# A change to a kernel

A Trainium2 kernel in raw Bass. Each change is traced through the code before it is run; then its result is given, and at the end why.

## The inputs

From the reference program:

~~~python
D_MODEL = 1024
BATCH = 1
SEQ = 512
DEPTH = 1
DEC_BATCH = 8
DEC_SEQ = 1
PAST_LEN = 4096
PAGE_SIZE = 128
HEAD_DIM = 64
NSA_HEADS = 8
NSA_KV_HEADS = 2
NSA_GROUP = NSA_HEADS // NSA_KV_HEADS
NSA_WIDTH = NSA_HEADS * HEAD_DIM
CMP_BLOCK = 32
CMP_STRIDE = 16
CMP_UNITS = CMP_BLOCK // CMP_STRIDE
SEL_BLOCK = 64
N_SELECT = 16
WINDOW = 512
DIFF_HEADS = 8
DIFF_QK_DIM = 32
DIFF_V_DIM = 2 * DIFF_QK_DIM
DIFF_WIDTH = DIFF_HEADS * DIFF_V_DIM
MIX_WIDTH = NSA_WIDTH + DIFF_WIDTH
KV_COLS = 2 * NSA_KV_HEADS * HEAD_DIM
DIFF_QK_COLS = DIFF_HEADS * 2 * DIFF_QK_DIM
PROJ_COLS = NSA_WIDTH + 3 * KV_COLS + 3 * NSA_HEADS + NSA_WIDTH + 2 * DIFF_QK_COLS + 2 * DIFF_WIDTH
ROPE_THETA = 500000.0
ROT_FRACTION = 4
Q_BLOCK = 128
NSA_Q_BLOCK = 64
NORM_EPS = 1e-6
NEG_INF = -1e30
FORCE_SCORE = 1e9
kernel_name = 'hymba_nsa_diffattn_decode_step'
~~~

The reference program's inputs, by name, type and shape:

~~~text
x_prompt: float32 [1, 512, 1024]
x_sample: float32 [8, 1, 1024]
cache_nsa_cmp_kv: float32 [1, 320, 128, 2, 2, 64]
cache_nsa_sel_kv: float32 [1, 320, 128, 2, 2, 64]
cache_diff_k: float32 [1, 320, 128, 8, 2, 32]
cache_diff_v: float32 [1, 320, 128, 8, 64]
state_nsa_win_kv: float32 [1, 8, 512, 2, 2, 64]
page_table: int32 [8, 32]
norm_w: float32 [1, 1024]
w_in: float32 [1, 1024, 3864]
nsa_q_norm: float32 [1, 64]
nsa_kc_norm: float32 [1, 64]
nsa_ks_norm: float32 [1, 64]
nsa_kw_norm: float32 [1, 64]
cmp_pos_k: float32 [1, 32, 64]
cmp_w1_k: float32 [1, 32, 64, 64]
cmp_w2_k: float32 [1, 64, 64]
cmp_pos_v: float32 [1, 32, 64]
cmp_w1_v: float32 [1, 32, 64, 64]
cmp_w2_v: float32 [1, 64, 64]
diff_q_norm: float32 [1, 32]
diff_k_norm: float32 [1, 32]
lambda_q1: float32 [1, 32]
lambda_k1: float32 [1, 32]
lambda_q2: float32 [1, 32]
lambda_k2: float32 [1, 32]
diff_out_norm: float32 [1, 64]
w_out: float32 [1, 1024, 1024]
~~~

## The kernel

This version passes the check below. Parts that the changes do not touch are left out, as marked.

~~~python
import numpy as np
import concourse.bass as bass
from concourse import mybir
from contextlib import ExitStack
F32 = mybir.dt.float32
I32 = mybir.dt.int32
ALU = mybir.AluOpType
ACT = mybir.ActivationFunctionType
AX = mybir.AxisListType
P = 128
D_MODEL, SEQ, DEC = 1024, 512, 8
PAST, PAGE, N_POOL = 4096, 128, 320
PAGES = PAST // PAGE
HD, NH, NKV, GRP = 64, 8, 2, 4
DH, DQ, DV = 8, 32, 64
KC = D_MODEL // P
TILES = SEQ // P
CHUNK, NCHUNK = 512, 8
COLS = CHUNK * NCHUNK
LP = 8
UNITS = PAST // 16
# ... lines 22 to 25 left out
N_TOP = 13
SP_SLOTS = 8
# ... lines 28 to 31 left out
C_QD, C_KD, C_QN = 0, 512, 1024
C_KS, C_KW, C_VS, C_VW = 1536, 1664, 1792, 1920
C_KVC, C_G, C_PAD, C_ZN, C_ZD, C_VD = 2048, 2304, 2328, 2560, 3072, 3584
N_NORM32, N_NORM64 = 32, 12
N_STAT = N_NORM32 + N_NORM64
CONST_COLS = {}
# ... lines 38 to 61 left out
    row = np.arange(P)
# ... lines 63 to 75 left out
    of, bg = row // 16, row % 16
# ... lines 77 to 79 left out
    add = np.where(cand < N_CAND, 2 * ((cand + 1) % 2) + (bg % 2)[:, None], 0)
# ... lines 81 to 85 left out
    at, cols = 0, []
# ... lines 87 to 91 left out
    return np.ascontiguousarray(np.concatenate(cols, axis=1))
def laid_out(x):
# ... lines 94 to 105 left out
    w_out = x["w_out"][0]
    w_out = np.concatenate([by_rgd(w_out[:512].T).T, w_out[512:]], axis=0)
# ... lines 108 to 119 left out
    pages_bg = np.repeat(np.concatenate([by_block, fixed], axis=2), NKV, axis=1).reshape(P, 11)
    dk = x["cache_diff_k"][0].reshape(n_pool, PAGE, 4, P)
    win = x["state_nsa_win_kv"][0]
# ... lines 123 to 130 stand in the diff
        "x_t": f(xs.T.reshape(KC, P, SEQ + DEC).transpose(1, 0, 2)),
        "w_in": f(w.reshape(KC, P, NCHUNK, CHUNK).transpose(2, 1, 0, 3).reshape(NCHUNK, P, KC * CHUNK)),
        "w_out": f(w_out.reshape(KC, P, D_MODEL).transpose(1, 0, 2)),
# ... lines 134 to 146 left out
def program(nc, src, dst):
    ctx = ExitStack()
    with ctx:
# ... lines 150 to 154 left out
        params = sb("params", [P, 512])
        norm_w = sb("norm_w", [P, KC + 1])
        att = sb("att", [P, 64])
# ... lines 158 to 163 left out
        bias = sb("bias", [P, 2, 2])
# ... lines 165 to 168 left out
        sample = sb("sample", [DEC, COLS])
        o_parts = sb("o_parts", [P, 3, DEC, GRP])
        o_diff = sb("o_diff", [P, 4, DEC])
# ... lines 172 to 176 left out
        proj = sb("proj", [P, TILES, COLS])
        ring = sb("ring", [P, 16384])
        wide = sb("wide", [P, 4104])
# ... lines 180 to 182 left out
        banks = ctx.enter_context(nc.psum_tensor("banks", [P, 8, 512], F32))
        xt_flat = xt[:, :, :].rearrange("p k n -> p (k n)")
        def const(name):
            at, n = CONST_COLS[name]
            return consts[:, at:at + n]
        d_weights, own_rows, own_weights = work[:, 0:64], work[:, 64:72], work[:, 72:80]
        lam_work = work[:, 80:144]
        ident = const("ident")
# ... lines 191 to 218 left out
        own = xn[:, 1024:1088].rearrange("p (j g) -> p j g", g=8)
# ... lines 220 to 240 left out
        c_max, neg_rs, eps_col, out_norm = att[:, 16:48], att[:, 48:52], att[:, 52:53], norm_w[:, KC:KC + 1]
# ... lines 242 to 246 left out
        def p_turned_d(h):
            return xt_flat[:, 1024 * h:1024 * h + 1024].rearrange("p (k n) -> p k n", k=TILES)
        def p_vc_block(r):
# ... lines 250 to 258 stand in the diff
        sel_rows = (work[:, 0:64], picked[:, 0:64])
        w_out = ring[:, 8192:16384].rearrange("p (k n) -> p k n", k=KC)
        x_again = ring[:, 0:4096].rearrange("p (t n) -> p t n", t=TILES)
        x_new_again = ring[0:DEC, 4096:5120]
        new_o_t = xt_flat[:, 0:64].rearrange("p (k n) -> p k n", k=KC)
        S = {}
        def s(name):
            if name not in S:
                S[name] = sem(name)
            return S[name]
# ... lines 269 to 276 left out
            return ap.unsqueeze(at).broadcast_to(list(ap.shape[:at]) + [n] + list(ap.shape[at:]))
        CHUNKS = NCHUNK
        FIRST_BANKS = (3, 4, 6, 7)
# ... lines 280 to 287 stand in the diff
        def turn_number(name):
            return TURNS.index(name)
        def turn_home(name):
# ... lines 291 to 294 left out
            return C_PAD - C_KVC if c == C_KVC // CHUNK else CHUNK
        def w_turn(c):
            return f"w_in{c % 2}", 16 * ((c + 1) // 2)
# ... lines 298 to 306 stand in the diff
            return 2 * (j // 4) + (0, 0, 1, 2)[j % 4]
        STEPS = {"sel_tensor": ("sel_scored", "sel_max_turned", "sel_max_back", "sel_summed", "sel_probs_turned", "sel_valued", "sel_out"),
                 "sel_vector": ("sel_placed", "sel_row_max", "sel_max_paired", "sel_max_neg", "sel_probs", "sel_probs_kept", "sel_values_kept", "sel_out_kept"),
# ... lines 310 to 315 left out
        def sel_step(n, name):
            return n * next(len(at) for at in STEPS.values() if name in at) + step(name)
        def page_dmas(eng, kind, cache, at, to, done):
            _, numbers = nc.values_load_multi_w_load_instructions(
# ... lines 320 to 324 left out
        def load_cmp(eng, kind, b, first=0, last=PAGES // 4):
# ... lines 326 to 331 left out
        def sel_ranked(eng, kind, q, first, last, done="sel_in"):
            _, blocks = nc.values_load_multi_w_load_instructions(
                ids[0:1, bass.ds(N_TOP * q + first - SEL_FIRST, last - first)], engines=[kind], min_val=0, max_val=N_POOL * 4 - 1,
                skip_runtime_bounds_check_because="the DMA checks its own address")
            for n, at in zip(range(first, last), blocks):
                eng.dma_start(sel_kv[64 * (n % 2):64 * (n % 2) + 64, q % 8, n // 2, :],
                              src["sel_cache"][bass.ds(at, 1), :, :].rearrange("o k n -> (o k) n")).then_inc(s(done), 16)
        def sel_fixed(eng, kind, b, done="sel_in"):
            halves = src["sel_cache"][:, :, :].rearrange("(a h g) k n -> a h k g n", h=2, g=2)
            for t in range(2):
                _, (at,) = nc.values_load_multi_w_load_instructions(
                    pages[0:1, bass.ds(b * PAGES + (PAGES - 1) * t, 1)], engines=[kind], min_val=0, max_val=N_POOL - 1,
                    skip_runtime_bounds_check_because="the DMA checks its own address")
# ... lines 345 to 351 stand in the diff
            def load_w(c):
                sp.dma_start(w_ring[:, c % 2, :, 0:width(c)], src["w_in"][c, :, :].rearrange("p (k n) -> p k n", k=KC)[:, :, 0:width(c)]
# ... lines 354 to 364 left out
            sp.dma_start(norm_w[:, :], src["norm_w"][:, :]).then_inc(s("norm_w_in"), 16)
# ... lines 366 to 422 left out
            for v in range(64):
                if v == 4:
                    sp.wait_ge(s("proj_ready"), 28)
                    sp.wait_ge(s("new_proj_ready"), 7)
                    for b in range(2):
                        sel_fixed(sp, mybir.EngineType.SP, b)
                    for q in range(4):
                        sel_load(q)
# ... lines 431 to 450 stand in the diff
            sp.wait_ge(s("p_dv_stored"), 16)
            sp.wait_ge(s("s_stored"), 16 * 7)
            sp.wait_ge(s("stored"), 16 * (1 + TILES + 1))
        @block.tensor
        def _(pe):
            mm, tr = nc.tensor.matmul, nc.tensor.transpose
# ... lines 457 to 524 left out
                    own = bass.AP(tensor=consts, offset=CONST_COLS["ident"][0] + 4 * g,
                                  ap=[[consts.shape[1], P], [40, 4], [1, GRP]])
# ... lines 527 to 741 left out
            def v_step(v):
                b, st = v // 8, v % 8
                pe.wait_ge(s(f"page_in{st % 4}"), 64 * (K_STEPS // 4 + 2 * b + st // 4 + 1))
                if st == 0 and b > 0:
                    pe.wait_ge(s("v_added"), b)
                for i in range(4):
                    last = mm(banks[32 * i:32 * i + 32, 7, :], probs_t[:, 4 * st + i, 32 * (b // 4):32 * (b // 4) + 32],
                              k_ring[:, st % 4, i, :], start=st == 0, stop=st == 7, tile_position=(0, 32 * i))
                last.then_inc(s("v_used"), 1)
# ... lines 751 to 776 left out
            def turn(j):
                r, tp, t, kind, n = duo(j)
# ... lines 779 to 785 left out
                for c in range(2):
                    if kind < 2 and c == 1:
                        break
                    for k in range(t + 1):
# ... lines 790 to 796 stand in the diff
                    pe.wait_ge(s("win_vector"), step("win_read"))
                if m > 0:
                    pe.wait_ge(s("pv_d_kept"), m)
                    pe.wait_ge(s("pv_n_kept"), m)
# ... lines 801 to 814 left out
                for g in range(2):
                    last = mm(banks[64 * g:64 * g + 64, 6, 256:512].rearrange("p (t n) -> p t n", t=2), p_vc_block(r)[:, 64 * g:64 * g + 64],
# ... lines 817 to 831 stand in the diff
                pe.wait_ge(s("pv_n_kept"), SEL_AT[n] // 8)
                for q in (0, 4, 1, 5, 2, 6, 3, 7):
                    last = mm(banks[32 * (q // 4):32 * (q // 4) + 32, 6, :], q_sel[:, 8 * n + q, :], sel_kv[:, q, :, 0:64],
                              start=q % 4 == 0, stop=q % 4 == 3, tile_position=(0, 32 * (q // 4)))
                last.then_inc(s("sel_tensor"), 1)
            def sel_turn_max(n):
                pe.wait_ge(s("sel_vector"), sel_step(n, "sel_row_max"))
                mm(banks[64:65, 6, 0:64], small[0:64, 0:1], ident[0:64, 0:64], start=True, stop=True,
                   tile_position=(0, 64)).then_inc(s("sel_tensor"), 1)
            def sel_turn_back(n):
                pe.wait_ge(s("sel_vector"), sel_step(n, "sel_max_paired"))
                mm(banks[64:128, 6, 64:65], sel_line[0:1, 0:64], ones[0:1, 0:1], start=True, stop=True,
                   tile_position=(0, 64)).then_inc(s("sel_tensor"), 1)
            def sel_sums(n):
                pe.wait_ge(s("sel_exps"), n + 1)
                mm(banks[64:128, 6, 72:73], const("pair")[0:64, 0:64], small[0:64, 2:3], start=True, stop=True,
                   tile_position=(0, 64)).then_inc(s("sel_tensor"), 1)
# ... lines 849 to 852 left out
                last.then_inc(s("sel_tensor"), 1)
            def sel_values(n):
# ... lines 855 to 861 left out
                last.then_inc(s("sel_tensor"), 1)
            def sel_turn_out(n):
                pe.wait_ge(s("sel_vector"), sel_step(n, "sel_values_kept"))
                for qh in range(2):
                    for g in range(2):
                        own = bass.AP(tensor=consts, offset=CONST_COLS["ident"][0] + 36 * g + 16 * qh,
# ... lines 868 to 870 left out
                last.then_inc(s("sel_tensor"), 1)
            for j in range(DUOS + 4):
                for n in range(2):
                    if j == SEL_AT[n] + 5:
# ... lines 875 to 880 stand in the diff
                        last = turn_own(win_rows, banks[:, 6, 256:288], half)
# ... lines 882 to 898 stand in the diff
                    if j == SEL_AT[n] + 1:
                        sel_turn_max(n)
                    if j == SEL_AT[n] + 2:
                        sel_turn_back(n)
                    if j == SEL_AT[n] + 3:
                        sel_sums(n)
                    if j == SEL_AT[n] + 4:
# ... lines 906 to 958 stand in the diff
            A = nc.scalar.activation
            act.wait_ge(s("x_tok_in"), 32)
# ... lines 961 to 963 left out
            A(x_new, x_new, ACT.Square, accum_out=x_rs[0:DEC, TILES:TILES + 1]).then_inc(s("x_squared"), 1)
            act.wait_ge(s("x_means"), 1)
            A(x_rs[:, :], x_rs[:, :], ACT.Sqrt).then_inc(s("x_roots"), 1)
            def keep_tile(n):
# ... lines 968 to 971 left out
                of = banks[:, FIRST_BANKS[t] if c == 0 else 3 + n % 2, 0:width(c)]
# ... lines 973 to 1123 left out
            def exps(j):
                r, tp, t, kind, n = duo(j)
# ... lines 1126 to 1132 left out
            def scale_first(j):
                r, tp, t, kind, n = duo(j)
                act.wait_ge(s("weighed"), nsa_rounds(j))
                e0 = e_slot(j, 0)[:, 0:n]
                A(e0, e0, ACT.Copy, scale=row_sum[:, j % 4, 0:1]).then_inc(s("scaled_first"), 1)
            def keep_b0(j):
                r, tp, t, kind, n = duo(j)
                act.wait_ge(s("turned_p"), j + 1)
                to = p_turned_d(0) if kind == 0 else p_turned_n[:, 2 * (kind - 2), :, :]
                A(to[:, 0:t + 1, P * (t % 2):P * (t % 2) + P], banks[:, 4, 0:n].rearrange("p (k n) -> p k n", n=P),
# ... lines 1143 to 1151 stand in the diff
                if 1 <= j < DUOS + 1 and (j - 1) % 4 >= 2:
                    scale_first(j - 1)
                if 2 <= j < DUOS + 2 and j % 4 != 3:
# ... lines 1155 to 1179 stand in the diff
            chain = Chain(dve, "vector_steps")
            L = chain.link
            def rotate(x, table, half, heads, rows, t1, t2):
# ... lines 1183 to 1189 left out
            HEADS = ((0, 16, DQ, Q_SCALE_D, ((0, 16, 0),)), (16, 16, DQ, None, ((0, 16, 32),)),
                     (32, 8, HD, Q_SCALE_N, ((0, 8, 64),)), (40, 4, HD, None, ((0, 2, 128), (2, 2, 192))))
            def heads_of(of, c):
                at, n, d, _, _ = HEADS[c]
                return of[:, c * CHUNK:c * CHUNK + n * d].rearrange("p (h d) -> p h d", d=d)
            def mean_squares(of, st, c, tmp):
                at, n, d, _, _ = HEADS[c]
# ... lines 1197 to 1270 left out
            V.tensor_reduce(small[:, 56:58], lam_work.rearrange("p (a d) -> p a d", a=2), AX.X, ALU.add).then_inc(s("lam_dots"), 1)
# ... lines 1272 to 1555 left out
            def keep_b1(j):
                r, tp, t, kind, n = duo(j)
                dve.wait_ge(s("turned_p"), j + 1)
                to = p_turned_d(1) if kind == 1 else p_turned_n[:, 2 * (kind - 2) + 1, :, :]
# ... lines 1560 to 1586 stand in the diff
                dve.wait_ge(s("sel_in"), 16 * (SEL_EARLY + SEL_SHARED * n))
                dve.wait_ge(s("sel_pool_in"), 16 * (SEL_DMAS * (n + 1) - SEL_EARLY - SEL_SHARED * n))
                dve.wait_ge(s("sel_cleared"), n + 1)
                for g in range(2):
                    to = sel_kv[64:128, :, SP_SLOTS - 1, 0].rearrange("p (b h) -> p h b", h=2)[:, g, :]
                    last = V.tensor_copy(to, k_new[64 * g:64 * g + 64, 4, 4 * n:4 * n + 4])
                last.then_inc(s("sel_vector"), 1)
            def sel_max(n):
                dve.wait_ge(s("sel_tensor"), sel_step(n, "sel_scored"))
# ... lines 1596 to 1598 left out
            def sel_pair(n):
                dve.wait_ge(s("sel_tensor"), sel_step(n, "sel_max_turned"))
# ... lines 1601 to 1606 left out
                dve.wait_ge(s("sel_tensor"), sel_step(n, "sel_max_back"))
                V.tensor_scalar(small[0:64, 1:2], banks[64:128, 6, 64:65], -1.0, None, ALU.mult).then_inc(s("sel_vector"), 1)
            def sel_scale(n):
                dve.wait_ge(s("sel_tensor"), sel_step(n, "sel_summed"))
                L(V.reciprocal(small[0:64, 3:4], banks[64:128, 6, 72:73]))
                V.tensor_scalar(p_sel, p_sel, small[0:64, 3:4], None, ALU.mult).then_inc(s("sel_vector"), 1)
            def sel_keep_probs(n):
                dve.wait_ge(s("sel_tensor"), sel_step(n, "sel_probs_turned"))
                for par in range(2):
                    of = banks[0:64, 6, :].rearrange("p (m q t r) -> p t m q r", m=SP_SLOTS, t=2, r=GRP)[:, par, :, :, :]
                    last = V.tensor_copy(p_sel_t[64 * par:64 * par + 64, :, :].rearrange("p m (q r) -> p m q r", r=GRP), of)
                last.then_inc(s("sel_vector"), 1)
            def sel_keep_values(n):
                dve.wait_ge(s("sel_tensor"), sel_step(n, "sel_valued"))
                V.tensor_copy(sel_rows[0], banks[:, 6, 128:192])
                V.tensor_copy(sel_rows[1], banks[:, 6, 192:256]).then_inc(s("sel_vector"), 1)
            def sel_keep_out(n):
                dve.wait_ge(s("sel_tensor"), sel_step(n, "sel_out"))
# ... lines 1625 to 1629 left out
            L(V.tensor_reduce(own_b, const("diag").rearrange("p (b h) -> p b h", b=4), AX.X, ALU.max))
            for j in range(DUOS + 4):
# ... lines 1632 to 1652 stand in the diff
                    if j == SEL_AT[n]:
                        sel_max(n)
# ... lines 1655 to 1661 left out
                        sel_keep_probs(n)
                    if j == SEL_AT[n] + 5:
# ... lines 1664 to 1693 stand in the diff
            L(V.tensor_tensor(d_new, d_new, out_stats.unsqueeze(2).broadcast_to([DEC, DH, DV]), ALU.mult))
# ... lines 1695 to 1721 stand in the diff
            pool.dma_start(dst["s_dk"][:, :], sample[:, C_KD:C_KD + 512]).then_inc(s("s_stored"), 16)
            for c, at in ((0, C_KS), (P, C_VS)):
                pool.dma_start(dst["s_sel"][:, c:c + P], sample[:, at:at + P]).then_inc(s("s_stored"), 16)
            for c, at in ((0, C_KW), (P, C_VW)):
                pool.dma_start(dst["s_win"][:, SEQ - 1, c:c + P], sample[:, at:at + P]).then_inc(s("s_stored"), 16)
            pool.wait_ge(s("kc_normed"), 1)
            pool.dma_start(w1_again, src["w1"][:, :, :, :, :].rearrange("p k h l e -> p (k h) (l e)")).then_inc(s("w1_again_in"), 16)
            pool.wait_ge(s("normed"), 4)
            for name, k_cols, v_cols in (("p_sel", C_KS, C_VS), ("p_win", C_KW, C_VW)):
                for c, at in ((0, k_cols), (P, v_cols)):
                    pool.dma_start(dst[name][:, c:c + P].rearrange("(t p) n -> p t n", p=P), proj[:, :, at:at + P]).then_inc(s("p_ks_stored"), 16)
            pool.wait_ge(s("proj_kept"), 20)
            pool.dma_start(dst["p_cmp"][:, :].rearrange("(t p) n -> p t n", p=P), proj[:, :, C_KVC:C_KVC + 256]).then_inc(s("p_cmp_stored"), 16)
            pool.wait_ge(s("new_proj_used"), 5)
            pool.dma_start(dst["s_cmp"][:, :], sample[:, C_KVC:C_KVC + 256]).then_inc(s("s_stored"), 16)
            pool.wait_ge(s("ranked"), 1)
            pool.wait_ge(s("cmp_tensor"), step("cmp_out"))
            pool.dma_start(win_kt, src["win_kt"][:, :, :]).then_inc(s("win_in"), 16)
            pool.wait_ge(s("win_tensor"), step("win_scored"))
            pool.dma_start(win_v, src["win_v"][:, :, :, :]).then_inc(s("win_in"), 16)
            pool.wait_ge(s("win_in"), 32)
            for b in range(DEC):
                pool.dma_start(win_v[0:1, b, 0, :], sample[b:b + 1, C_VW:C_VW + P]).then_inc(s("win_new_in"), 16)
            pool.wait_ge(s("proj_ready"), 32)
            pool.wait_ge(s("proj_kept"), 32)
            pool.dma_start(dst["p_dv"][:, :].rearrange("(t p) n -> p t n", p=P), proj[:, :, C_VD:C_VD + 512]).then_inc(s("p_dv_stored"), 16)
            pool.wait_ge(s("new_proj_used"), 8)
            pool.dma_start(dst["s_dv"][:, :], sample[:, C_VD:C_VD + 512]).then_inc(s("s_stored"), 16)
            pool.wait_ge(s("pages_in"), 16)
            pool.wait_ge(s("index_ready"), 1)
            for n in range(2):
                if n == 1:
# ... lines 1754 to 1761 stand in the diff
                pool.wait_ge(s("sel_cleared"), n + 1)
                for b in range(4):
# ... lines 1764 to 1767 left out
_OUTS = {"y_p": (SEQ, D_MODEL), "y_s": (DEC, D_MODEL), "p_cmp": (SEQ, 256), "p_sel": (SEQ, 256), "p_win": (SEQ, 256),
         "p_dk": (SEQ, 512), "p_dv": (SEQ, 512), "s_cmp": (DEC, 256), "s_sel": (DEC, 256), "s_win": (DEC, SEQ, 256),
         "s_dk": (DEC, 512), "s_dv": (DEC, 512)}
def build(nc, arrays):
    src = {k: nc.dram_tensor(f"in_{k}", a.shape, mybir.dt.from_np(a.dtype), kind="ExternalInput").ap() for k, a in arrays.items()}
    dst = {k: nc.dram_tensor(f"out_{k}", shape, F32, kind="ExternalOutput").ap() for k, shape in _OUTS.items()}
# ... lines 1774 to 1788 left out
~~~

## The check

Each version is built for the chip and then run in the instruction-level simulator with its race detector on. The run must end, and the outputs must be finite and agree with the reference within bounds. A version can fail by a data race, a semaphore race, a deadlock, NaN or inf, wrong values, a read of memory that it has not written, or a refusal by the build. The simulator fills memory that was never written with NaN and refuses most reads of bytes that still belong to an earlier tile.

## Change 1, to the kernel above

~~~diff
--- before.py
+++ after.py
@@ -123,8 +123,11 @@
     row = [x["diff_q_norm"][0], x["diff_k_norm"][0], x["nsa_q_norm"][0], x["nsa_ks_norm"][0], x["nsa_kw_norm"][0],
            x["nsa_kc_norm"][0], x["diff_out_norm"][0], x["lambda_q1"][0], x["lambda_k1"][0], x["lambda_q2"][0],
            x["lambda_k2"][0]]
+    heads = z((GRP, 32, 2, 64), np.float32)
+    heads[:, 0, 0], heads[:, 16, 1] = 1.0, 1.0
     return {
         "consts": const_table(),
+        "heads": f(heads.reshape(P, P)),
         "params": f(np.concatenate(row)[None, :]),
         "norm_w": f(np.concatenate([x["norm_w"][0].reshape(KC, P).T, np.tile(x["diff_out_norm"][0], 2)[:, None]], axis=1)),
         "x_nat": f(xs),
@@ -250,9 +253,12 @@
             return proj[:, r, C_PAD + 8:C_PAD + 8 + P]
         def z_t(k):
             return proj[:, :, C_ZN + P * k:C_ZN + P * k + P]
-        def root(r):
-            return wide[:, 512 * r:512 * r + 512]
-        v_own, own_b = xt_flat[:, 2048:2560], att[:, 53:57]
+        def squares(r):
+            return xt_flat[:, 3072 + 256 * r:3072 + 256 * r + 256]
+        def v_own(half):
+            return xt_flat[:, 2048 + 512 * half:2048 + 512 * half + 512]
+        own_b, out_scale, head_rows = att[:, 53:57], squares(0), params[:, 384:512]
+        head_cols = const("blk64")[:, 48:80]
         p_sel = q_nsa[0:64, :, :].rearrange("p b n -> p (b n)")
         p_sel_t = spread[:, :].rearrange("p (m n) -> p m n", m=SP_SLOTS)
         sel_line = work[0:1, 80:144]
@@ -280,8 +286,9 @@
         K_STEPS, K_TURN, K_LATE = 64, 6, (3, 2, 2)
         V_EARLY = 4
         DUOS, SETS = 64, 8
-        SEL_AT = (20, 52)
-        PICK_AT = (29, 61)
+        SEL_AT = (12, 36)
+        PICK_AT, NORM_AT, Y_AT = 65, 44, (52, 55, 60, 63)
+        V_NONE, V_MORE = (15, 33, 36, 39, 42, 44, 47, 50), (54, 57, 59, 62)
         TURNS = ["qd0", "qd1", "qd2", "qd3", "kc0", "kc1", "kc2", "kc3", "kd0", "kd1", "kv0", "kv1", "kd2", "kd3",
                  "qn0", "qn1", "qn2", "qn3", "ks", "kw", "z0", "z1", "z2", "z3", "z4", "z5", "z6", "z7"]
         N_TURNS = len(TURNS)
@@ -298,9 +305,19 @@
         def late_k(i):
             before = K_TURN * 6 + sum(K_LATE[n % 3] for n in range(min(i, 12)))
             return range(before, before + (K_LATE[i % 3] if i < 12 else 0))
+        def of_set(m):
+            return m % GRP, 1 - m // GRP
         def duo(j):
-            r, tp, t, kind = j // 16, (j // 8) % 2, 2 * ((j // 8) % 2) + (j % 8) // 4, j % 4
-            return r, tp, t, kind, P * (t + 1)
+            r, tp = of_set(j // 8)
+            t = 2 * tp + (j % 8) // 4
+            return r, tp, t, j % 4, P * (t + 1)
+        def spread_at(half, r):
+            return banks[:, 4 + r // 2 if half else 6, 256 * (r % 2):256 * (r % 2) + 256]
+        V_ROUNDS = [j for j in range(DUOS) for _ in range(int(j not in V_NONE) + int(j in V_MORE))]
+        def v_steps(j):
+            return [V_EARLY + n for n, at in enumerate(V_ROUNDS) if at == j]
+        def y_steps(j):
+            return [n for p, at in enumerate(Y_AT) for n in range(KC * p, KC * p + KC) if at + (n % KC) // 3 == j]
         def copies_before(j, b):
             return 3 * (j // 4) + ((0, 1, 1, 2), (0, 0, 1, 2))[b][j % 4]
         def nsa_rounds(j):
@@ -345,7 +362,8 @@
                 eng.dma_start(sel_kv[64 * t:64 * t + 64, 2 * (b % 4):2 * (b % 4) + 2, 0, :],
                               halves[bass.ds(at, 1), t, :, :, :].rearrange("o k g n -> (o k) g n")).then_inc(s(done), 16)
         SEL_FIRST, SEL_LAST = 2, 2 + N_TOP
-        SEL_DMAS, SEL_EARLY, SEL_SHARED = 4 * 2 + 8 * N_TOP, 2 * 2 + 4 * N_TOP, 2 * N_TOP
+        SEL_DMAS, SEL_EARLY, SEL_SHARED = 4 * 2 + 8 * N_TOP, 2 * 2 + 5 * N_TOP, 3 * N_TOP
+        SEL_MORE, W_OUT_AT = 25, V_EARLY + next(v for v in range(64) if v >= V_EARLY and V_ROUNDS[v - V_EARLY] > SEL_AT[1] + 4)
         block = ctx.enter_context(nc.Block())
         @block.sync
         def _(sp):
@@ -431,20 +449,29 @@
                 if v == 8:
                     sp.wait_ge(s("proj_ready"), 32)
                     sp.wait_ge(s("new_proj_ready"), NCHUNK)
+                if v == SEL_MORE:
+                    sp.wait_ge(s("sel_tensor"), sel_step(0, "sel_valued"))
+                if SEL_MORE <= v < SEL_MORE + N_TOP:
+                    n = SEL_FIRST + v - SEL_MORE
+                    sel_ranked(sp, mybir.EngineType.SP, 13, n, n + 1)
+                if v in (W_OUT_AT, W_OUT_AT + 2):
+                    c = (v - W_OUT_AT) // 2
+                    if c == 0:
+                        sp.wait_ge(s("sel_tensor"), sel_step(1, "sel_valued"))
+                    sp.dma_start(w_out[:, :, 512 * c:512 * c + 512], src["w_out"][:, :, 512 * c:512 * c + 512]).then_inc(s(f"w_out_in{c}"), 16)
                 load_v(v)
-            sp.wait_ge(s("sel_tensor"), sel_step(1, "sel_valued"))
-            sp.dma_start(w_out, src["w_out"][:, :, :]).then_inc(s("w_out_in"), 16)
             sp.wait_ge(s("v_used"), 64)
             sp.dma_start(x_again, src["x_nat"][0:SEQ, :].rearrange("(t p) n -> p t n", p=P)).then_inc(s("x_again_in"), 16)
             sp.dma_start(x_new_again, src["x_nat"][SEQ:SEQ + DEC, :]).then_inc(s("x_again_in"), 16)
             sp.dma_start(dst["s_win"][:, 0:SEQ - 1, :].rearrange("b (s k) n -> b s (k n)", s=7),
                          src["win_nat"][:, 1:SEQ, :].rearrange("b (s k) n -> b s (k n)", s=7)).then_inc(s("stored"), 16)
-            for n, t in enumerate((0, 1, 3, 2)):
+            for n, t in enumerate((2, 3, 0, 1)):
                 if n == TILES - 1:
                     sp.wait_ge(s("new_y_ready"), 1)
                     sp.dma_start(dst["y_s"][:, :], sample[:, 1024:2048]).then_inc(s("stored"), 16)
                 sp.wait_ge(s("y_ready"), n + 1)
-                sp.dma_start(dst["y_p"][t * P:(t + 1) * P, :], proj[:, t, 1024:2048]).then_inc(s("stored"), 16)
+                at = 1024 if t < 2 else C_ZN
+                sp.dma_start(dst["y_p"][t * P:(t + 1) * P, :], proj[:, t, at:at + 1024]).then_inc(s("stored"), 16)
             sp.wait_ge(s("p_dk_stored"), 16)
             sp.wait_ge(s("p_ks_stored"), 64)
             sp.wait_ge(s("p_cmp_stored"), 16)
@@ -790,7 +817,7 @@
                         last = tr(banks[:, 4 + (kind if kind < 2 else c), P * k:P * k + P], e_slot(j, c)[:, P * k:P * k + P], ident)
                 last.then_inc(s("turned_p"), 1)
             def values(m):
-                r, tp = m // 2, m % 2
+                r, tp = of_set(m)
                 pe.wait_ge(s("b0_kept"), 6 * m + 6)
                 pe.wait_ge(s("b1_kept"), 6 * m + 6)
                 if m == 0:
@@ -817,15 +844,58 @@
                               proj[:, 2 * tp:2 * tp + 2, C_KVC + P * g:C_KVC + P * g + P], start=False, stop=True,
                               tile_position=(0, 64 * g), skip_group_check=True)
                 last.then_inc(s("pv_n"), 1)
-            def pick(half):
-                pe.wait_ge(s("v_added"), 4 * half + 4)
-                pe.wait_ge(s("pv_d_kept"), 3 + 4 * half)
-                pe.wait_ge(s("pv_n_kept"), 3 + 4 * half)
-                for m in range(4):
-                    own = const("diag").rearrange("p (b m h) -> p m b h", b=4, m=4)[:, m, :, :]
-                    last = mm(banks[:, 6, 8 * m:8 * m + 8].rearrange("p (b h) -> p b h", b=4), v_own[:, P * m:P * m + P], own,
-                              start=True, stop=True)
+            def pick():
+                pe.wait_ge(s("v_added"), DEC)
+                for half in range(2):
+                    for m in range(4):
+                        own = const("diag").rearrange("p (b m h) -> p m b h", b=4, m=4)[:, m, :, :]
+                        at = 32 * half + 8 * m
+                        last = mm(banks[:, 7, at:at + 8].rearrange("p (b h) -> p b h", b=4), v_own(half)[:, P * m:P * m + P], own,
+                                  start=True, stop=True)
                 last.then_inc(s("v_picked"), 1)
+            def out_sums(half):
+                if half == 0:
+                    pe.wait_ge(s("pv_d_kept"), GRP + 1)
+                    pe.wait_ge(s("pv_n_kept"), GRP + 1)
+                pe.wait_ge(s("out_squared"), GRP * (half + 1))
+                for r in range(GRP):
+                    last = mm(banks[32 * r:32 * r + 32, 6 - half, 0:256], head_cols, squares(r), start=True, stop=True,
+                              tile_position=(0, 32 * r))
+                last.then_inc(s("out_summed"), 1)
+            def out_spread(half, pair):
+                pe.wait_ge(s("heads_in"), 16)
+                pe.wait_ge(s("out_inverse"), half + 1)
+                if half == 0 and pair == 1:
+                    pe.wait_ge(s("out_gated"), 2)
+                for r in (2 * pair, 2 * pair + 1):
+                    last = mm(spread_at(half, r), head_rows[32 * r:32 * r + 32, :], out_scale[32 * r:32 * r + 32, :],
+                              start=True, stop=True, tile_position=(32 * r, 0))
+                last.then_inc(s("out_spread"), 1)
+            def out_block(t, k):
+                at = C_QN + P * k if k < 4 else C_QD + P * (k - 4)
+                return proj[:, t, at:at + P]
+            def y_step(n):
+                p, k = n // KC, n % KC
+                t, c = 2 + p % 2, p // 2
+                if n == 0:
+                    pe.wait_ge(s("out_gated"), GRP)
+                if k == 0 and p % 2 == 0:
+                    pe.wait_ge(s("pv_d_kept"), Y_AT[p] // 8)
+                    pe.wait_ge(s("pv_n_kept"), Y_AT[p] // 8)
+                    pe.wait_ge(s(f"w_out_in{c}"), 16)
+                if k == 0 and p > 0:
+                    pe.wait_ge(s("y_kept"), p)
+                last = mm(banks[:, 6, :], out_block(t, k), w_out[:, k, 512 * c:512 * c + 512], start=k == 0, stop=k == KC - 1)
+                if k == KC - 1:
+                    last.then_inc(s("y_out"), 1)
+            def turn_new_out():
+                pe.wait_ge(s("o_diff_kept"), 1)
+                for r in range(GRP):
+                    for br in range(4):
+                        of = o_parts[:, br, :, r] if br < 3 else o_diff[:, r, :]
+                        last = mm(banks[32 * br:32 * br + DEC, 7, P * r:P * r + P], of, ident, start=True, stop=True,
+                                  tile_position=(0, 32 * br))
+                last.then_inc(s("new_out_turned"), 1)
             def sel_scores(n):
                 pe.wait_ge(s("sel_vector"), sel_step(n, "sel_placed"))
                 pe.wait_ge(s("pv_d_kept"), SEL_AT[n] // 8)
@@ -875,6 +945,13 @@
                         sel_values(n)
                 if j < DUOS:
                     scores_of(j)
+                if j == NORM_AT:
+                    out_sums(0)
+                if j in (NORM_AT + 2, NORM_AT + 4):
+                    out_spread(0, (j - NORM_AT) // 2 - 1)
+                if j not in Y_AT:
+                    for n in y_steps(j):
+                        y_step(n)
                 if j == 1:
                     pe.wait_ge(s("win_vector"), step("win_rows_kept"))
                     for half in range(2):
@@ -882,17 +959,24 @@
                     last.then_inc(s("win_tensor"), 1)
                 if j >= 10 and j % 8 == 2:
                     m = j // 8 - 1
-                    if m in (3, 7):
-                        pe.wait_ge(s("o_diff_kept"), m // 4 + 1)
+                    if m == 5:
+                        pe.wait_ge(s("out_gated"), GRP)
+                    if m >= 6:
+                        pe.wait_ge(s("y_kept"), 2 * m - 10)
                     if m in (SEL_AT[0] // 8, SEL_AT[1] // 8):
                         pe.wait_ge(s("sel_vector"), sel_step(0 if m == SEL_AT[0] // 8 else 1, "sel_out_kept"))
                     values(m)
                 if 2 <= j < DUOS + 2:
                     turn(j - 2)
-                if j in PICK_AT:
-                    pick(PICK_AT.index(j))
-                if j + V_EARLY < 64:
-                    v_step(j + V_EARLY)
+                if j == PICK_AT:
+                    pick()
+                if j == PICK_AT + 2:
+                    turn_new_out()
+                for v in v_steps(j):
+                    v_step(v)
+                if j in Y_AT:
+                    for n in y_steps(j):
+                        y_step(n)
                 for n in range(2):
                     if j == SEL_AT[n]:
                         sel_scores(n)
@@ -906,53 +990,40 @@
                         sel_turn_probs(n)
                     if j == SEL_AT[n] + 5:
                         sel_turn_out(n)
+            def y_part(t, k):
+                for c in range(2):
+                    last = mm(banks[:, 2 * t + c, :], out_block(t, k), w_out[:, k, 512 * c:512 * c + 512], start=k == 0, stop=k == KC - 1)
+                return last
             pe.wait_ge(s("exps"), DUOS)
-            for br in range(3):
-                for r in range(GRP):
-                    last = tr(banks[0:DEC, br, P * r:P * r + P], o_parts[:, br, :, r], ident)
-            pe.wait_ge(s("o_diff_kept"), 2)
-            for m in range(4):
-                last = tr(banks[0:DEC, 3, P * m:P * m + P], o_diff[:, m, :], ident)
-            last.then_inc(s("new_out_turned"), 1)
+            for k in range(3):
+                y_part(0, k)
+            out_sums(1)
+            for k in range(3):
+                y_part(1, k)
             pe.wait_ge(s("pv_n_kept"), SETS)
-            for r in range(GRP):
-                pe.wait_ge(s("out_squared"), r + 1)
-                mm(banks[:, 4 + r, :], const("blk64"), root(r), start=True, stop=True).then_inc(s("out_summed"), 1)
-            def y_part(t, k, first, last_one):
-                at = C_QN + P * k if k < 4 else C_QD + P * (k - 4)
-                o = proj[:, t, at:at + P]
-                for c in range(2):
-                    last = mm(banks[:, 2 * t + c, :], o, w_out[:, k, 512 * c:512 * c + 512], start=first, stop=last_one)
-                return last
-            pe.wait_ge(s("w_out_in"), 16)
-            pe.wait_ge(s("new_out_read"), 1)
-            for t in range(2):
-                for k in range(4):
-                    y_part(t, k, k == 0, False)
+            y_part(0, 3)
+            out_spread(1, 0)
+            out_spread(1, 1)
+            y_part(1, 3)
             for k in range(4, KC):
-                pe.wait_ge(s("out_gated"), k - 3)
-                for t in range(2):
-                    last = y_part(t, k, False, k == KC - 1)
-                    if k == KC - 1:
-                        last.then_inc(s("y_summed"), 1)
+                pe.wait_ge(s("out_gated"), GRP + k - 3)
+                last = y_part(0, k)
+            last.then_inc(s("y_summed"), 1)
             pe.wait_ge(s("new_gated"), 1)
-            pe.wait_ge(s("out_roots"), GRP)
             for k in range(KC):
-                last = tr(banks[:, 4, DEC * k:DEC * k + DEC], sample[:, P * k:P * k + P], ident[0:DEC, 0:DEC])
+                last = tr(banks[:, 7, DEC * k:DEC * k + DEC], sample[:, P * k:P * k + P], ident[0:DEC, 0:DEC])
             last.then_inc(s("new_o_turned"), 1)
-            for k in range(KC):
-                last = y_part(3, k, k == 0, k == KC - 1)
-            last.then_inc(s("y_summed"), 1)
+            for k in (4, 5):
+                y_part(1, k)
             pe.wait_ge(s("new_o_kept"), 1)
-            pe.wait_ge(s("y_ready"), 1)
             for c in range(2):
                 for m in range(2):
                     for i in range(4):
-                        last = mm(banks[32 * i:32 * i + DEC, c, :], new_o_t[:, i + 4 * m, :], w_out[:, i + 4 * m, 512 * c:512 * c + 512],
+                        last = mm(banks[32 * i:32 * i + DEC, 6 + c, :], new_o_t[:, i + 4 * m, :], w_out[:, i + 4 * m, 512 * c:512 * c + 512],
                                   start=m == 0, stop=m == 1, tile_position=(0, 32 * i))
             last.then_inc(s("new_y_summed"), 1)
-            for k in range(KC):
-                last = y_part(2, k, k == 0, k == KC - 1)
+            for k in (6, 7):
+                last = y_part(1, k)
             last.then_inc(s("y_summed"), 1)
         @block.scalar
         def _(act):
@@ -1143,9 +1214,23 @@
                   ACT.Copy).then_inc(s("b0_kept"), 1)
             def keep_d(m):
                 act.wait_ge(s("pv_n"), m + 1)
-                q = C_QD + P * (m // 2)
-                A(proj[:, 2 * (m % 2):2 * (m % 2) + 2, q:q + P], banks[:, 6, 0:256].rearrange("p (t n) -> p t n", t=2),
+                r, tp = of_set(m)
+                A(proj[:, 2 * tp:2 * tp + 2, C_QD + P * r:C_QD + P * r + P], banks[:, 6, 0:256].rearrange("p (t n) -> p t n", t=2),
                   ACT.Copy).then_inc(s("pv_d_kept"), 1)
+            def square(m):
+                r, tp = of_set(m)
+                act.wait_ge(s("pv_d_kept"), m + 1)
+                if m >= GRP:
+                    act.wait_ge(s("out_spread"), 2)
+                A(squares(r).rearrange("p (t n) -> p t n", t=2), proj[:, 2 * tp:2 * tp + 2, C_QD + P * r:C_QD + P * r + P],
+                  ACT.Square).then_inc(s("out_squared"), 1)
+            def out_roots(half):
+                act.wait_ge(s("out_summed"), half + 1)
+                A(out_scale, banks[:, 6 - half, 0:256], ACT.Sqrt, bias=eps_col, scale=1.0 / DV).then_inc(s("out_roots"), 1)
+            def keep_y(p):
+                t, c = 2 + p % 2, p // 2
+                act.wait_ge(s("y_out"), p + 1)
+                A(proj[:, t, C_ZN + 512 * c:C_ZN + 512 * c + 512], banks[:, 6, :], ACT.Copy).then_inc(s("y_kept"), 1)
             for j in range(DUOS + 4):
                 if j < DUOS:
                     exps(j)
@@ -1155,25 +1240,29 @@
                     keep_b0(j - 2)
                 if j >= 10 and j % 8 == 2:
                     keep_d(j // 8 - 1)
-                if j == 30:
+                for m in range(SETS):
+                    if j == (8 * m + 11 if m != GRP else 8 * m + 19):
+                        square(m)
+                if j == NORM_AT:
+                    out_roots(0)
+                if j - 2 in Y_AT:
+                    keep_y(Y_AT.index(j - 2))
+                for n in range(2 * j, min(2 * j + 2, N_TOP)):
+                    sel_ranked(act, mybir.EngineType.Activation, 7, SEL_FIRST + n, SEL_FIRST + n + 1)
+                if j == SEL_AT[0] + 6:
                     act.wait_ge(s("sel_tensor"), sel_step(0, "sel_valued"))
-                if 30 <= j < 43:
-                    for n in range(2 * (j - 30), 2 * (j - 29)):
+                if SEL_AT[0] + 6 <= j < SEL_AT[0] + 19:
+                    for n in range(2 * (j - SEL_AT[0] - 6), 2 * (j - SEL_AT[0] - 5)):
                         sel_ranked(act, mybir.EngineType.Activation, 14 + n // N_TOP, SEL_FIRST + n % N_TOP, SEL_FIRST + n % N_TOP + 1)
                 for n in range(2):
                     if j == SEL_AT[n] + 2:
                         act.wait_ge(s("sel_vector"), sel_step(n, "sel_max_neg"))
                         A(p_sel, banks[0:64, 6, :], ACT.Exp, bias=small[0:64, 1:2], accum_out=small[0:64, 2:3]).then_inc(s("sel_exps"), 1)
-            act.wait_ge(s("pv_d_kept"), SETS)
-            for r in range(GRP):
-                A(root(r).rearrange("p (t n) -> p t n", t=TILES), proj[:, :, C_QD + P * r:C_QD + P * r + P], ACT.Square).then_inc(s("out_squared"), 1)
-            for r in range(GRP):
-                act.wait_ge(s("out_summed"), r + 1)
-                A(root(r), banks[:, 4 + r, :], ACT.Sqrt, bias=eps_col, scale=1.0 / DV).then_inc(s("out_roots"), 1)
+            out_roots(1)
             act.wait_ge(s("new_out_means"), 1)
             A(out_stats, out_stats, ACT.Sqrt).then_inc(s("new_out_roots"), 1)
             act.wait_ge(s("new_o_turned"), 1)
-            A(new_o_t, banks[:, 4, 0:DEC * KC].rearrange("p (k n) -> p k n", k=KC), ACT.Copy).then_inc(s("new_o_kept"), 1)
+            A(new_o_t, banks[:, 7, 0:DEC * KC].rearrange("p (k n) -> p k n", k=KC), ACT.Copy).then_inc(s("new_o_kept"), 1)
         @block.vector
         def _(dve):
             V = nc.vector
@@ -1560,27 +1649,36 @@
                 V.tensor_copy(to[:, 0:t + 1, P * (t % 2):P * (t % 2) + P], banks[:, 5, 0:n].rearrange("p (k n) -> p k n", n=P)
                               ).then_inc(s("b1_kept"), 1)
             def keep_n(m):
-                r, tp = m // 2, m % 2
+                r, tp = of_set(m)
                 dve.wait_ge(s("pv_d_kept"), m + 1)
                 V.tensor_tensor(proj[:, 2 * tp:2 * tp + 2, C_QN + P * r:C_QN + P * r + P],
                                 banks[:, 6, 256:512].rearrange("p (t n) -> p t n", t=2), z_t(r)[:, 2 * tp:2 * tp + 2, :],
                                 ALU.mult).then_inc(s("pv_n_kept"), 1)
             def add_v(b):
                 dve.wait_ge(s("v_used"), 8 * b + 8)
-                own = own_b[:, b % 4:b % 4 + 1]
-                if b == 4:
-                    dve.wait_ge(s("v_picked"), 1)
+                own, to = own_b[:, b % 4:b % 4 + 1], v_own(b // 4)
                 if b % 4 == 0:
-                    V.tensor_scalar(v_own, banks[:, 7, :], own, None, ALU.mult).then_inc(s("v_added"), 1)
+                    V.tensor_scalar(to, banks[:, 7, :], own, None, ALU.mult).then_inc(s("v_added"), 1)
                 else:
                     dve.wait_ge(s("v_added"), b)
-                    V.scalar_tensor_tensor(v_own, banks[:, 7, :], own, v_own, ALU.mult, ALU.add).then_inc(s("v_added"), 1)
-            def keep_v(half):
-                dve.wait_ge(s("v_picked"), half + 1)
-                for h in range(2):
-                    last = V.tensor_copy(o_diff[64 * h:64 * h + 64, :, 4 * half:4 * half + 4],
-                                         banks[64 * h:64 * h + 64, 6, 0:32].rearrange("p (m b h) -> p h m b", m=4, b=4)[:, h, :, :])
+                    V.scalar_tensor_tensor(to, banks[:, 7, :], own, to, ALU.mult, ALU.add).then_inc(s("v_added"), 1)
+            def keep_v():
+                dve.wait_ge(s("v_picked"), 1)
+                for half in range(2):
+                    for h in range(2):
+                        of = banks[64 * h:64 * h + 64, 7, 32 * half:32 * half + 32].rearrange("p (m b h) -> p h m b", m=4, b=4)
+                        last = V.tensor_copy(o_diff[64 * h:64 * h + 64, :, 4 * half:4 * half + 4], of[:, h, :, :])
                 last.then_inc(s("o_diff_kept"), 1)
+            def invert_roots(half):
+                dve.wait_ge(s("out_roots"), half + 1)
+                V.reciprocal(out_scale, out_scale).then_inc(s("out_inverse"), 1)
+            def gate(half, r):
+                tp = 1 - half
+                dve.wait_ge(s("out_spread"), 2 * half + r // 2 + 1)
+                o = proj[:, 2 * tp:2 * tp + 2, C_QD + P * r:C_QD + P * r + P]
+                of = spread_at(half, r).rearrange("p (t n) -> p t n", t=2)
+                L(V.scalar_tensor_tensor(o, of, out_norm, o, ALU.mult, ALU.mult))
+                V.tensor_tensor(o, o, z_t(4 + r)[:, 2 * tp:2 * tp + 2, :], ALU.mult).then_inc(s("out_gated"), 1)
             def sel_clear():
                 V.memset(sel_kv[64:128, :, SP_SLOTS - 1, :], 0.0).then_inc(s("sel_cleared"), 1)
             def sel_place(n):
@@ -1632,21 +1730,27 @@
                 for n in range(2):
                     if j == SEL_AT[n] + 5:
                         sel_keep_values(n)
-                if j < DUOS and j % 8 == V_EARLY:
-                    add_v(j // 8)
+                for b in range(DEC):
+                    if j == V_ROUNDS[8 * b + 7 - V_EARLY] + 1:
+                        add_v(b)
                 if j < DUOS:
                     mask_max(j)
                 if j == 1:
                     dve.wait_ge(s("win_tensor"), step("win_out"))
                     V.tensor_copy(o_parts[:, 2, :, :], banks[:, 6, 256:288].rearrange("p (b r) -> p b r", r=GRP)).then_inc(s("win_vector"), 1)
-                if j - 1 in PICK_AT:
-                    keep_v(PICK_AT.index(j - 1))
+                if j == PICK_AT + 1:
+                    keep_v()
                 if 1 <= j < DUOS + 1:
                     scale(j - 1)
                 if 2 <= j < DUOS + 2 and j % 4 != 2:
                     keep_b1(j - 2)
                 if j >= 11 and j % 8 == 3:
                     keep_n(j // 8 - 1)
+                if j == NORM_AT + 1:
+                    invert_roots(0)
+                if j in (NORM_AT + 2, NORM_AT + 4):
+                    gate(0, j - NORM_AT - 2)
+                    gate(0, j - NORM_AT - 1)
                 for n in range(2):
                     if j == SEL_AT[n] - 1:
                         sel_place(n)
@@ -1664,30 +1768,32 @@
                         sel_keep_out(n)
                         if n == 0:
                             sel_clear()
+            dve.wait_ge(s("x_again_in"), 32)
+            dve.wait_ge(s("y_kept"), 4)
+            for t in (2, 3):
+                y = proj[:, t, C_ZN:C_ZN + 1024]
+                V.tensor_tensor(y, y, x_again[:, t, :], ALU.add).then_inc(s("y_ready"), 1)
+            invert_roots(1)
             dve.wait_ge(s("new_out_turned"), 1)
             o_new = sample[:, 0:512].rearrange("p (h d) -> p h d", d=HD)
             d_new = sample[:, 512:1024].rearrange("p (h d) -> p h d", d=HD)
-            scratch = xt_flat[0:DEC, 512:1024].rearrange("p (h d) -> p h d", d=HD)
+            scratch = xt_flat[0:DEC, 2048:2560].rearrange("p (h d) -> p h d", d=HD)
             dve.wait_ge(s("s_stored"), 16 * 7)
             for br in range(3):
                 w = new_gates.rearrange("p (b h) -> p b h", b=3)[:, br, :].unsqueeze(2).broadcast_to([DEC, NH, HD])
-                of = banks[0:DEC, br, :].rearrange("p (h d) -> p h d", d=HD)
+                of = banks[32 * br:32 * br + DEC, 7, :].rearrange("p (h d) -> p h d", d=HD)
                 L(V.tensor_tensor(scratch if br else o_new, of, w, ALU.mult))
                 if br:
                     L(V.tensor_tensor(o_new, o_new, scratch, ALU.add))
             L(V.tensor_tensor(scratch, sample[:, C_VD:C_VD + 512].rearrange("p (h d) -> p h d", d=HD),
                               own_a.unsqueeze(2).broadcast_to([DEC, DH, DV]), ALU.mult))
-            V.tensor_tensor(d_new, scratch, banks[0:DEC, 3, :].rearrange("p (h d) -> p h d", d=HD), ALU.add).then_inc(s("new_out_read"), 1)
+            V.tensor_tensor(d_new, scratch, banks[96:96 + DEC, 7, :].rearrange("p (h d) -> p h d", d=HD), ALU.add).then_inc(s("new_out_read"), 1)
             dve.wait_ge(s("new_out_read"), 1)
             L(V.tensor_tensor(scratch, d_new, d_new, ALU.mult))
             L(V.tensor_reduce(out_stats, scratch, AX.X, ALU.add))
             V.tensor_scalar(out_stats, out_stats, 1.0 / DV, EPS, ALU.mult, ALU.add).then_inc(s("new_out_means"), 1)
             for r in range(GRP):
-                o = proj[:, :, C_QD + P * r:C_QD + P * r + P]
-                dve.wait_ge(s("out_roots"), r + 1)
-                L(V.reciprocal(root(r), root(r)))
-                L(V.scalar_tensor_tensor(o, o, out_norm, root(r).rearrange("p (t n) -> p t n", t=TILES), ALU.mult, ALU.mult))
-                V.tensor_tensor(o, o, z_t(4 + r), ALU.mult).then_inc(s("out_gated"), 1)
+                gate(1, r)
             dve.wait_ge(s("new_out_roots"), 1)
             L(V.reciprocal(out_stats, out_stats))
             L(V.tensor_scalar(out_stats, out_stats, 1.0 - LAM_INIT, None, ALU.mult))
@@ -1695,27 +1801,26 @@
             L(V.tensor_tensor(d_new, d_new, bc(params[0:DEC, 320:384], DH, 1), ALU.mult))
             gated = sample[:, 0:1024].rearrange("p (u n) -> p u n", u=2)
             V.tensor_tensor(gated, gated, new_z, ALU.mult).then_inc(s("new_gated"), 1)
-            dve.wait_ge(s("x_again_in"), 32)
             dve.wait_ge(s("new_z_gated"), 1)
             def add_x(t, turn):
                 dve.wait_ge(s("y_summed"), turn)
                 V.tensor_tensor(proj[:, t, 1024:2048].rearrange("p (c n) -> p c n", c=2), banks[:, 2 * t:2 * t + 2, :],
                                 x_again[:, t, :].rearrange("p (c n) -> p c n", c=2), ALU.add).then_inc(s("y_ready"), 1)
             add_x(0, 1)
-            add_x(1, 2)
-            add_x(3, 3)
             dve.wait_ge(s("new_y_summed"), 1)
             y = sample[:, 1024:2048].rearrange("p (c n) -> p c n", c=2)
-            L(V.tensor_tensor(y, banks[0:DEC, 0:2, :], x_new_again.rearrange("p (c n) -> p c n", c=2), ALU.add))
+            L(V.tensor_tensor(y, banks[0:DEC, 6:8, :], x_new_again.rearrange("p (c n) -> p c n", c=2), ALU.add))
             for i in range(1, 4):
-                last = V.tensor_tensor(y, y, banks[32 * i:32 * i + DEC, 0:2, :], ALU.add)
+                last = V.tensor_tensor(y, y, banks[32 * i:32 * i + DEC, 6:8, :], ALU.add)
                 if i < 3:
                     L(last)
             last.then_inc(s("new_y_ready"), 1)
-            add_x(2, 4)
+            add_x(1, 2)
         @block.gpsimd
         def _(pool):
             pool.dma_start(pages_bg[:, :], src["pages_bg"][:, :]).then_inc(s("pages_bg_in"), 16)
+            pool.wait_ge(s("lam_dots"), 1)
+            pool.dma_start(head_rows, src["heads"][:, :]).then_inc(s("heads_in"), 16)
             pool.wait_ge(s("normed"), 2)
             pool.dma_start(dst["p_dk"][:, :].rearrange("(t p) n -> p t n", p=P), proj[:, :, C_KD:C_KD + 512]).then_inc(s("p_dk_stored"), 16)
             pool.wait_ge(s("new_normed"), 2)
@@ -1754,8 +1859,8 @@
                     pool.wait_ge(s("sel_tensor"), sel_step(0, "sel_valued"))
                 for b in range(2 + 2 * n, 4 + 4 * n):
                     sel_fixed(pool, mybir.EngineType.Pool, b, "sel_pool_in")
-                for q in range(4 + 4 * n, 8 + 8 * n):
-                    if q < 14:
+                for q in range(4 + 4 * n, 7 + 8 * n):
+                    if q < 13:
                         sel_ranked(pool, mybir.EngineType.Pool, q, SEL_FIRST, 6, "sel_pool_in")
                         sel_ranked(pool, mybir.EngineType.Pool, q, 6, 10, "sel_pool_in")
                         sel_ranked(pool, mybir.EngineType.Pool, q, 10, SEL_LAST, "sel_pool_in")
~~~

### Trace

1. Hunks in order.
- Inputs: new `heads` [128,128].
- Names: `root` goes; `squares(r)` is xt_flat 3072..4095, `v_own(half)` 2048..3071, `out_scale`=`squares(0)`, `head_rows`=params 384..511, `head_cols`=blk64 48..79.
- Schedule: SEL_AT (12,36), PICK_AT 65, NORM_AT 44, Y_AT, V_NONE/V_MORE, `of_set`, `V_ROUNDS`.
- Selection: new SEL_EARLY/SEL_SHARED. Q 7 moves to ACT, q 13 to SP, and w_out loads in two halves.
- SP: store order (2,3,0,1), with C_ZN as home for tiles 2 and 3.
- PE: `pick`, `out_sums`, `out_spread`, `y_step`, `turn_new_out`, new tail.
- ACT: `square`, `out_roots`, `keep_y`.
- DVE: `gate`, `invert_roots`, `keep_v`, new tail.
- Pool: heads DMA, shorter q range.

2. Selection counts. n=0 on `sel_in`: SP 2*2 fixed + 4*13 = 56, and ACT q 7 gives 13, at j=0..6, two per round and one at j=6. Sum 69 = 4+5*13. Pool: b 2,3 give 4, q 4..6 give 39, sum 43 = 112-69. n=1: SP q 13 gives 13 and ACT q 14,15 give 26, so 39 = SEL_SHARED. Pool: 8 fixed + q 8..12 = 65, sum 73; 43+73 = 116 = 224-69-39. All totals agree. Could n=1 increments fill the n=0 wait? They follow `sel_valued` of n=0, which follows `sel_place(0)`.

3. ACT's q 7 has no `index_ready` wait of its own. It follows `exps(0)`, which consumes scores that PE issues in this loop. Matmuls complete in program order, so the last projection's weight reads would be behind it. The order against the writer of `ids` lies in left-out lines (`exps`, `mask_max`, the index code); this stays a risk, not a finding.

4. V rounds: 64-8+4 = 60 = 64-V_EARLY. Groups end at n=3,11,19,27,35,43,51,59, hence j=3,11,20,28,38,51,57,63. `add_v` then runs at 4,12,21,29,39,52,58,64, before `mask_max`. No group begins in the round where the previous one ends (n=51 is the second of j=57, n=52 is at 58), so `v_added` cannot lock PE against DVE.

5. SP waits inside the page stream. SEL_MORE=25 waits for `sel_valued`(0) at PE j=17, where PE needs pages only to v=20. W_OUT_AT = 4+41 = 45 waits for `sel_valued`(1) at j=41; n=37 there is v=41. Neither holds a page PE needs first. The w_out columns are ring 8192..16383, freed by the last selection values; c=0 and c=1 have separate semaphores, waited by y parts 0 and 2.

6. Selection on bank 6. At j=12 `sel_scores` needs 12//8=1 kept set; `values(0)` is at j=10. The out step is at 17 and `values(1)` at 18 waits `sel_out_kept`. For n=1: 36//8=4, `values(3)` at 34, `values(4)` at 42. The six-round distance equals the old 20/26 and 52/58.

7. `of_set`: m 0..3 are tiles 2,3, m 4..7 tiles 0,1. Could stale upper blocks of `p_turned_d` now reach tile 0? The old order also ran tile pair 0 after pair 1 from m=2 on, so the reader already coped with such leftovers.

8. Norm of half 0. Squares 0..3 at ACT j=11,19,27,35 give `out_squared` 4 before j=44. `out_sums(0)` also waits 5 kept sets (m=4 at 42, `keep_n` at 43). ACT roots at 44, DVE inverse at 45, spreads at 46 and 48, gates (0,1) at 46 and (2,3) at 48. The second spread waits `out_gated` 2; `values(5)` at 50 waits 4. Square(4), at j=51, overwrites `out_scale` and waits `out_spread` 2. Squares 5,6,7 come at 51,59,67, inside range(68).

9. Arithmetic. blk64 columns 48..63 sum head 0, 64..79 head 1, so each 32-row band holds head 0 in rows 0..15 and head 1 in 16..31. `heads` sets row 0 to output columns 0..63 and row 16 to 64..127. The spread restores one inverse root per head dimension. The zero-weight rows hold finite roots because all 32 columns were written.

10. Row tiles: `out_spread` issues r=0 at (0,0) and r=1 at (32,0), both into bank 6, with no wait between. The Trainium skill's PSUM page says different row tiles must not write one bank at once and that the chip raises a collision. Both are on one in-order PE queue, at disjoint columns, and the writes complete in issue order. Whether the simulator reports overlap within one engine is not printed. This is the main danger, for B.

11. `heads_in`: Pool waits `lam_dots`, after the lambda products have been read, then overwrites params 384..511. The parameter row is 384 values before the lambdas, so used weights (320..383) survive.

12. Y parts. p 0 runs at 52..54, p 1 at 55..57, p 2 at 60..62, p 3 at 63..65. `keep_y` at 54,57,62,65. `values(6)` at 58 waits 2, `values(7)` at 66 waits 4. p 2 waits 7 kept sets (m=6 at 58, DVE 59). Inputs are tiles 2,3, sets 0..3, plus four gates. `keep_y` overwrites z columns of tiles 2,3 only, whose readers (`keep_n` 0..3, half-0 gates) PE has waited for.

13. Tail. `pick` at 65 waits `v_added` 8; `keep_v` at 66; `turn_new_out` at 67 rewrites bank 7. `out_sums(1)` uses bank 5, freed by `b1_kept` 48 at `values(7)`; spreads use 4 and 5 after `out_inverse` 2. DVE's inverse needs `x_again_in` (after `v_used` 64) and `y_kept` 4, neither dependent on the tail. `y_part(0,0..2)` needs sets 4..6, covered by the wait for 7; k=3 follows 8. `out_gated` runs 5..8. New y uses banks 6,7 after `new_o_kept` and kept sets. `scratch` covers `v_own(0)`, read before `new_out_turned`.

14. Stores: `y_ready` 1,2 are tiles 2,3, then add_x(0), add_x(1); SP takes 2,3,0,1 and the `stored` total is still 6. Each new vector operation has at most one PSUM input.

15. Forecast: no fault is certain. The riskiest new access is the row-tiled pair into bank 6, held by PE queue order and disjoint columns; next, ACT's read of `ids`. Counts, banks and waits close, so a pass is expected.

Verdict before the run: it passes the check (chance of passing: 73 in 100).

### Result

The version failed with a data race.

~~~text
PsumBankConflict: PSUM bank conflict (core 0): PE WRITE(banks) and the earlier PE WRITE(banks) both use PSUM bank 6, partitions 0-31, and nothing orders them: the earlier instruction is PE instruction #2265 and engine PE is only synchronized with PE instructions through #2258. PSUM collision: two Tensor Engine matmuls from different row tiles (stationary operands at SBUF partitions 0 and 32, tiling mode 32x128) write the same PSUM bank quadrant (partitions 0-127 and 0-127) without ordering. The PE array runs different row tiles of one tiling mode concurrently; on trn2 this is NRT error 1004 (PSUM_COLLISION) at 4 or more fp32 columns per matmul and silently wrong sums at 1-2 columns.
Prior Instruction I-8525 :  PE Matmult wait:S[out_inverse]>=1 out=[dt.float32@banks_set+3072:[[4096, 128], [1, 256]]] in=[dt.float32@xt_set+3072:[[4160, 32], [1, 256]], dt.float32@params_set+384:[[512, 32], [1, 128]]] start_tensor_calc=True stop_tensor_calc=True tile_size=(32, 128) tile_position=(0, 0) 
Current Instruction I-8526 :  PE Matmult out=[dt.float32@banks_set+3328:[[4096, 128], [1, 256]]] in=[dt.float32@xt_set+136192:[[4160, 32], [1, 256]], dt.float32@params_set+16768:[[512, 32], [1, 128]]] start_tensor_calc=True stop_tensor_calc=True tile_size=(32, 128) tile_position=(32, 0)  update:S[out_spread]++1
~~~

## Trying a fix

Step 10 named this pair: prior I-8525 at tile_position (0, 0) and current I-8526 at (32, 0), both bank 6; queue order does not order row tiles. `out_spread(1, pair)` repeats it in banks 4 and 5. Each odd `r` needs a wait for its predecessor's completion; half 0 has one bank.

~~~diff
--- before.py
+++ after.py
@@ -869,7 +869,8 @@
                     pe.wait_ge(s("out_gated"), 2)
                 for r in (2 * pair, 2 * pair + 1):
-                    last = mm(spread_at(half, r), head_rows[32 * r:32 * r + 32, :], out_scale[32 * r:32 * r + 32, :],
-                              start=True, stop=True, tile_position=(32 * r, 0))
-                last.then_inc(s("out_spread"), 1)
+                    if r % 2:
+                        pe.wait_ge(s("out_spread"), GRP * half + r)
+                    mm(spread_at(half, r), head_rows[32 * r:32 * r + 32, :], out_scale[32 * r:32 * r + 32, :],
+                       start=True, stop=True, tile_position=(32 * r, 0)).then_inc(s("out_spread"), 1)
             def out_block(t, k):
                 at = C_QN + P * k if k < 4 else C_QD + P * (k - 4)
@@ -1222,5 +1223,5 @@
                 act.wait_ge(s("pv_d_kept"), m + 1)
                 if m >= GRP:
-                    act.wait_ge(s("out_spread"), 2)
+                    act.wait_ge(s("out_spread"), GRP)
                 A(squares(r).rearrange("p (t n) -> p t n", t=2), proj[:, 2 * tp:2 * tp + 2, C_QD + P * r:C_QD + P * r + P],
                   ACT.Square).then_inc(s("out_squared"), 1)
@@ -1675,5 +1676,5 @@
             def gate(half, r):
                 tp = 1 - half
-                dve.wait_ge(s("out_spread"), 2 * half + r // 2 + 1)
+                dve.wait_ge(s("out_spread"), GRP * half + 2 * (r // 2) + 2)
                 o = proj[:, 2 * tp:2 * tp + 2, C_QD + P * r:C_QD + P * r + P]
                 of = spread_at(half, r).rearrange("p (t n) -> p t n", t=2)
~~~

Each odd `r` waits for the matmul before it, at counts 1, 3, 5 and 7, so no two row tiles share a bank unordered. `gate` waits 2, 4, 6, 8, still for a whole pair, and `square` waits 4, all spreads of half 0. The second pair of half 0 is already behind `out_gated` 2. No wait forms a cycle. The remaining risk is a later fault in the new tail that this one hid. Chance of passing: 70 in 100.

The patched version passed the check.

The run confirms that ordering each pair removes the report; the patched version was not run on a chip. The patch cures the fault: each odd `r` waits for its neighbour's completion, and the readers' counts follow. It gives up the overlap inside each pair and keeps the rest of the change. No run tested the half-1 waits alone, since the first report ended the check at half 0.

## Why change 1 failed

The Trainium skill's PSUM page decides the case: different row tiles may not access one bank at the same time, and software has to order them. Before the change, `mm(banks[:, 4 + r, :], const("blk64"), root(r), ...)` took all 128 rows and gave each `r` its own bank, so no row tiles could meet. The same page puts this on a chip as error 1004 at 4 or more columns; these matmuls write 256.

The trace in hindsight. Step 10 went wrong. It found the exact pair and the rule, called it the main danger, then leaned on "the writes complete in issue order". Completion in order was taken for absence of overlap. The Trainium skill's tensor page has matmuls on different row tiles starting about 4 ns apart, so both can be writing at once. `tile_position=(32 * r, 0)`, bank 6 for both `r` and the lone increment after the loop showed this before the run.

Step 15 repeated the error as "held by PE queue order and disjoint columns". Step 13 noted that the half-1 spreads use banks 4 and 5 but did not test each pair, although `4 + r // 2` puts r=0,1 together and r=2,3 together.

Step 3's worry about ACT reading `ids` turns on left-out lines. The repair does not touch it, and the passing run, with its race detector on, reported nothing there. The selection and `V_ROUNDS` counts recount correctly.

To carry over. When a change adds matmuls on different row tiles, list the bank and partition quadrant of each output. Two different row tiles of one tiling mode may not write the same one without an order that passes through the first one's completion, whatever their columns and despite the shared PE queue.
